# A change to a kernel

A Trainium2 kernel in Tile. Each change is traced through the code before it is run; then its result is given, and at the end why.

## The inputs

From the reference program:

~~~python
D_MODEL = 2048
BATCH = 1
SEQ = 256
DEPTH = 1
GRID_W = 64
N_MEM = 256
HEAD_DIM = 128
NA_HEADS = 8
NA_WIN_ROWS = 8
NA_WIN_COLS = 16
SG_GROUPS = 4
SG_CHUNK = 128
MEM_HEADS = 4
D_NA = NA_HEADS * HEAD_DIM
D_SG = SG_GROUPS * HEAD_DIM
D_MEM = MEM_HEADS * HEAD_DIM
D_MIX = D_NA + D_SG + D_MEM
D_IN = 3 * D_NA + 2 * D_SG + D_MEM
D_FF = 5632
EPS = 1e-6
NEG_INF = -1e30
kernel_name = "hybrid_natten_gmlp_memxattn_macaron"
_drawn_inputs = setup_inputs
def setup_inputs(seed: int = 0) -> dict:
    key = jax.random.key(seed)
    ks = jax.random.split(key, 32)
    L = DEPTH
    def nrm(k, shape, scale):
        return jax.random.normal(k, shape, jnp.float32) * scale
    def gain(k, shape):
        return 1.0 + 0.05 * jax.random.normal(k, shape, jnp.float32)
    return {
        "x": nrm(ks[0], (BATCH, SEQ, D_MODEL), 1.0),
        "mem": nrm(ks[1], (BATCH, N_MEM, D_MODEL), 1.0),
        "ffn1_norm_pre": gain(ks[2], (L, D_MODEL)),
        "ffn1_w_gate_up": nrm(ks[3], (L, D_MODEL, 2 * D_FF), D_MODEL ** -0.5),
        "ffn1_w_down": nrm(ks[4], (L, D_FF, D_MODEL), D_FF ** -0.5),
        "ffn1_norm_post": gain(ks[5], (L, D_MODEL)),
        "mix_norm_pre": gain(ks[6], (L, D_MODEL)),
        "mem_norm": gain(ks[7], (L, D_MODEL)),
        "w_in": nrm(ks[8], (L, D_MODEL, D_IN), D_MODEL ** -0.5),
        "w_mem_kv": nrm(ks[9], (L, D_MODEL, 2 * D_MEM), D_MODEL ** -0.5),
        "na_rpb": nrm(ks[10], (L, NA_HEADS, 2 * NA_WIN_ROWS - 1, 2 * NA_WIN_COLS - 1), 0.1),
        "sg_ln_gain": gain(ks[11], (L, SG_GROUPS, HEAD_DIM)),
        "sg_ln_bias": nrm(ks[12], (L, SG_GROUPS, HEAD_DIM), 0.02),
        "sg_w_spatial": nrm(ks[13], (L, SG_GROUPS, SG_CHUNK, SG_CHUNK), SG_CHUNK ** -0.5),
        "sg_b_spatial": nrm(ks[14], (L, SG_GROUPS, SG_CHUNK), 0.02),
        "out_norm_na": gain(ks[15], (L, D_NA)),
        "out_norm_sg": gain(ks[16], (L, D_SG)),
        "out_norm_mem": gain(ks[17], (L, D_MEM)),
        "w_out": nrm(ks[18], (L, D_MIX, D_MODEL), D_MIX ** -0.5),
        "mix_norm_post": gain(ks[19], (L, D_MODEL)),
        "ffn2_norm_pre": gain(ks[20], (L, D_MODEL)),
        "ffn2_w_gate_up": nrm(ks[21], (L, D_MODEL, 2 * D_FF), D_MODEL ** -0.5),
        "ffn2_w_down": nrm(ks[22], (L, D_FF, D_MODEL), D_FF ** -0.5),
        "ffn2_norm_post": gain(ks[23], (L, D_MODEL)),
        "final_norm": gain(ks[24], (L, D_MODEL)),
    }
def setup_inputs(seed=0):
    import zlib
    import numpy as np
    out = dict(_drawn_inputs(seed))
    spreads = {}
    factors = {'sg_ln_gain': 3.228,
     'sg_ln_bias': 8.0,
     'sg_b_spatial': 8.0,
     'out_norm_sg': 3.215,
     'out_norm_mem': 3.365,
     'ffn2_norm_post': 3.634}
    for name, (base, spread) in spreads.items():
        noise = np.random.default_rng([zlib.crc32(name.encode()), seed]).standard_normal(out[name].shape)
        drawn = base * np.exp(spread * noise) if base else spread * noise
        out[name] = __import__('jax').numpy.asarray(drawn.astype(out[name].dtype))
    for name, factor in factors.items():
        out[name] = (out[name] * factor).astype(out[name].dtype)
    return out
~~~

## The kernel

This version passes the check below.

~~~python
import bisect
from contextlib import ExitStack
import concourse.bass as bass
import concourse.tile as tile
from concourse import mybir
from concourse.masks import make_identity
from concourse._compat import with_exitstack
F32 = mybir.dt.float32
F32R = mybir.dt.float32r
AF = mybir.ActivationFunctionType
ALU = mybir.AluOpType
AX = mybir.AxisListType
ET = mybir.EngineType
P = 128
T = 256
NT = T // P
D = 2048
FF = 5632
CH = 512
KG = 4
EPS = 1e-6
WARM = 9
TURN = 16
NA_H = 8
SG_G = 4
MEM_H = 4
HD = 128
D_NA = NA_H * HD
D_SG = SG_G * HD
D_MEM = MEM_H * HD
SCALE = HD ** -0.5
GELU_A = 0.7978845608028654
GELU_B = GELU_A * 0.044715
C_F1, C_MIX, C_MEM, C_F2, C_OUT, C_BS, C_MH = 0, 16, 32, 48, 64, 80, 84
N_COLS = 88
@with_exitstack
def encoder_layer(ctx: ExitStack, tc: tile.TileContext, x, xt, mem, memt, f1_gu, f1_dn, f2_gu, f2_dn, w_in, w_kv, w_out,
                  cols, bias, ws_t, rows, out):
    nc = tc.nc
    PS = bass.MemoryType.PSUM
    const = ctx.enter_context(tc.tile_pool(name="const", bufs=1))
    res = ctx.enter_context(tc.tile_pool(name="res", bufs=1))
    actp = ctx.enter_context(tc.tile_pool(name="actp", bufs=8))
    wraw = ctx.enter_context(tc.tile_pool(name="wraw", bufs=3))
    wsp = ctx.enter_context(tc.tile_pool(name="wsp", bufs=4))
    tmp = ctx.enter_context(tc.tile_pool(name="tmp", bufs=7))
    rowp = ctx.enter_context(tc.tile_pool(name="rowp", bufs=1))
    small = ctx.enter_context(tc.tile_pool(name="small", bufs=4))
    scratch = ctx.enter_context(tc.tile_pool(name="scratch", bufs=2, space=bass.MemoryType.DRAM))
    psum = ctx.enter_context(tc.tile_pool(name="psum", bufs=8, space=PS))
    ctx.enter_context(tc.manual_schedule(engines={ET.PE, ET.SP}))
    ident = const.tile([P, P], F32, name="ident")
    make_identity(nc, ident)
    ones = const.tile([P, P], F32, name="ones")
    nc.gpsimd.memset(ones, 1.0)
    col = const.tile([P, N_COLS], F32, name="col")
    mhalf = col[:, C_MH:C_MH + 4]
    H = res.tile([P, NT, D], F32, name="H")
    nc.scalar.dma_start(out=col, in_=cols)
    warm = tmp.tile([P, CH], F32, name="warm", tag="junk", bufs=1)
    nc.scalar.activation(out=warm[:, 0:1], in_=ones[:, 0:1], func=AF.Tanh)
    warm_ps = psum.tile([P, CH], F32, name="warm_ps", tag="ps")
    for i in range(WARM):
        nc.tensor.matmul(warm_ps[:, 0:P], lhsT=ones, rhs=ones, start=True, stop=True)
    side = []
    step = [0]
    def later(delay, fn, makes=None, t=None):
        bisect.insort(side, (step[0] + delay, fn, makes, t), key=lambda e: e[0])
    def run_side(pair=None, t=None):
        n = sum(1 for e in side if e[0] <= step[0])
        if pair is not None:
            for i, e in enumerate(side):
                if e[2] is pair and (t is None or e[3] is None or e[3] == t):
                    n = max(n, i + 1)
        for _ in range(n):
            side.pop(0)[1]()
    def run_all():
        while side:
            side.pop(0)[1]()
    def rsqrt_mean(ss, n, k=1, mul=1.0):
        s = 1.0 / (mul * mul)
        v = small.tile([P, k], F32, name="rv", tag=f"rv{k}")
        nc.vector.tensor_scalar(out=v, in0=ss, scalar1=s / n, scalar2=s * EPS, op0=ALU.mult, op1=ALU.add)
        r = small.tile([P, k], F32, name="rr", tag=f"rsq{k}", bufs=8)
        nc.gpsimd.tensor_tensor(out=r, in0=v, in1=mhalf[:, 0:k], op=ALU.pow)
        return r
    def sum_cols(parts):
        s = small.tile([P, 1], F32, name="ssum")
        nc.vector.reduce_sum(out=s, in_=parts, axis=AX.X)
        return s
    def square_sums(srcs):
        parts = small.tile([P, len(srcs)], F32, name="ssp", tag=f"ssp{len(srcs)}")
        for i, s in enumerate(srcs):
            square(s, parts[:, i:i + 1])
        return parts
    def square(src, acc):
        junk = tmp.tile([P, CH], F32, name="junk", tag="junk", bufs=1)
        nc.scalar.activation(out=junk, in_=src, func=AF.Square, accum_out=acc)
    def act_pair(name):
        hi = actp.tile([P, KG, T], F32R, name=f"h_{name}", tag="ahi")
        lo = actp.tile([P, KG, T], F32R, name=f"l_{name}", tag="alo")
        return hi, lo
    def split_out(src, hi, lo, scale=None):
        if scale is None:
            nc.scalar.copy(out=hi, in_=src)
            nc.vector.tensor_tensor(out=lo, in0=src, in1=hi.bitcast(F32), op=ALU.subtract)
        else:
            nc.scalar.activation(out=hi, in_=src, func=AF.Copy, scale=scale)
            nc.vector.scalar_tensor_tensor(out=lo, in0=src, scalar=scale, in1=hi.bitcast(F32),
                                           op0=ALU.mult, op1=ALU.subtract)
    def transpose4(src, t, pair, gcol=None, eng=None):
        pt = psum.tile([P, KG, P], F32, name="pt", tag="ps")
        for j in range(KG):
            nc.tensor.transpose(out=pt[:, j, :], in_=src[:, j * P:(j + 1) * P], identity=ident)
        hi, lo = pair
        ts = slice(t * P, (t + 1) * P)
        if gcol is not None:
            v = tmp.tile([P, CH], F32, name="tg", tag="tmp").rearrange("p (j n) -> p j n", j=KG)
            if eng is nc.scalar:
                for j in range(KG):
                    nc.scalar.activation(out=v[:, j, :], in_=pt[:, j, :], func=AF.Copy,
                                         scale=col[:, gcol + j:gcol + j + 1])
            else:
                nc.vector.tensor_tensor(out=v, in0=pt, in1=col[:, gcol:gcol + KG].unsqueeze(2).to_broadcast([P, KG, P]),
                                        op=ALU.mult)
            pt = v
        split_out(pt, hi[:, :, ts], lo[:, :, ts])
    def turn(b, c, srcs, pair):
        B = P // KG
        for t in range(NT):
            nc.vector.transpose(out=b[:, t, :], in_=srcs[t])
        d = scratch.tile([P, NT, CH], F32, name="blkd", tag="blkd")
        nc.gpsimd.dma_start(out=d, in_=b)
        for q in range(KG):
            nc.gpsimd.dma_start(out=c[q * B:(q + 1) * B].rearrange("i t (a c) -> i t a c", a=KG),
                                in_=d[:, :, q * P:(q + 1) * P].rearrange("(a i) t c -> i t a c", a=KG))
        def split(t):
            v = c[:, t, :].rearrange("p (a k j) -> p k a j", a=KG, k=KG)
            hi, lo = [x[:, :, t * P:(t + 1) * P].rearrange("p k (a j) -> p k a j", a=KG) for x in pair]
            split_out(v, hi, lo)
        return split
    def load_T(src, q, pair, gcol, half, eng, r=None):
        hi, lo = pair
        raw = tmp.tile([P, CH], F32, name="rawT", tag="tmp").rearrange("p (j n) -> p j n", j=2)
        eng.dma_start(out=raw, in_=src[2 * q + half])
        for j in range(2):
            kt = 2 * half + j
            g = col[:, gcol + q * KG + kt:gcol + q * KG + kt + 1]
            if r is None:
                split_out(raw[:, j, :], hi[:, kt, :], lo[:, kt, :], g)
            else:
                nc.vector.scalar_tensor_tensor(out=raw[:, j, :], in0=raw[:, j, :], scalar=g, in1=r, op0=ALU.mult,
                                               op1=ALU.mult)
        if r is not None:
            split_out(raw, hi[:, 2 * half:2 * half + 2, :], lo[:, 2 * half:2 * half + 2, :])
    def load_unit(w, k0, nk, c0, fine=False):
        raw = wraw.tile([P, KG, CH], F32, name="raw", tag="raw")
        src = w[c0 // CH, k0 // KG][:, k0 % KG:k0 % KG + nk, :]
        for j in range(0, nk, 1 if fine else nk):
            e = j + 1 if fine else nk
            nc.sync.dma_start(out=raw[:, j:e, :], in_=src[:, j:e, :])
        got = []
        for j in range(0, nk, 2):
            hi = wsp.tile([P, 2, CH], F32R, name="whi", tag="whi")
            lo = wsp.tile([P, 2, CH], F32R, name="wlo", tag="wlo")
            for i in range(0, 2, 1 if fine else 2):
                a, b = slice(i, i + 1 if fine else 2), slice(j + i, j + i + 1 if fine else j + 2)
                nc.scalar.copy(out=hi[:, a, :], in_=raw[:, b, :])
                nc.vector.tensor_tensor(out=lo[:, a, :], in0=raw[:, b, :], in1=hi[:, a, :].bitcast(F32), op=ALU.subtract)
            got.append((hi, lo))
        return got
    def mm_unit(ps, t, pair, half, w, first, last):
        hi, lo = pair
        whi, wlo = w
        ts = slice(t * P, (t + 1) * P)
        for j in range(2):
            kt = 2 * half + j
            f, l = first and j == 0, last and j == 1
            nc.tensor.matmul(ps, lhsT=hi[:, kt, ts], rhs=whi[:, j, :], start=f, stop=False)
            nc.tensor.matmul(ps, lhsT=hi[:, kt, ts], rhs=wlo[:, j, :], start=False, stop=False)
            nc.tensor.matmul(ps, lhsT=lo[:, kt, ts], rhs=whi[:, j, :], start=False, stop=l)
    def gemm(pairs, w, k0, c0, skew_in=False, skew_out=False, feed=None, nk=KG, done=None):
        ps = [psum.tile([P, CH], F32, name=f"pg{t}", tag="ps") for t in range(NT)]
        n = 2 * len(pairs)
        units = []
        order = [(u, t) for u in range(n) for t in range(NT)]
        S = min(4, n)
        if skew_in:
            order = [(u, t) for t in range(NT) for u in range(S)] + [(u, t) for u, t in order if u >= S]
        if skew_out:
            order = [(u, t) for u, t in order if u < n - S] + [(u, t) for t in range(NT) for u in range(n - S, n)]
        for u, t in order:
            while len(units) <= u:
                if feed:
                    feed(len(units))
                units += load_unit(w, k0 + 2 * len(units), nk, c0, nk < KG and len(units) < 2)
            run_side(pairs[u // 2], t)
            mm_unit(ps[t], t, pairs[u // 2], u % 2, units[u], u == 0, u == n - 1)
            if done and u == n - 1:
                done(t, ps[t])
            step[0] += 1
            run_side()
        return ps
    def gemm_pair(pairs, w, k0, cols, done):
        ps = [[psum.tile([P, CH], F32, name=f"pg{t}", tag="ps") for t in range(NT)] for _ in cols]
        n = 2 * len(pairs)
        for us in (range(0, n - 2, 2), range(n - 2, n, 2)):
            for g, c0 in enumerate(cols):
                for u0 in us:
                    for u, unit in enumerate(load_unit(w, k0 + 2 * u0, KG, c0), u0):
                        for t in range(NT):
                            run_side(pairs[u // 2], t)
                            mm_unit(ps[g][t], t, pairs[u // 2], u % 2, unit, u == 0, u == n - 1)
                            if u == n - 1:
                                done(g, t, ps[g][t])
                            step[0] += 1
                            run_side()
    def gemm_T(pairs, w, c0, done):
        ps = [psum.tile([P, CH], F32, name=f"pT{h}", tag="ps")[:, 0:T] for h in range(4)]
        n = 2 * len(pairs)
        units = []
        order = [(u, h) for u in range(n - 2) for h in range(4)] + [(u, h) for h in range(4) for u in (n - 2, n - 1)]
        for i, (u, h) in enumerate(order):
            while len(units) <= u:
                units += load_unit(w, 2 * len(units), KG, c0)
            pair = pairs[u // 2]
            run_side(pair)
            hi, lo = pair
            whi, wlo = units[u]
            hs = slice(h * P, (h + 1) * P)
            for j in range(2):
                kt = 2 * (u % 2) + j
                f, l = u == 0 and j == 0, u == n - 1 and j == 1
                nc.tensor.matmul(ps[h], lhsT=whi[:, j, hs], rhs=hi[:, kt, :], start=f, stop=False)
                nc.tensor.matmul(ps[h], lhsT=whi[:, j, hs], rhs=lo[:, kt, :], start=False, stop=False)
                nc.tensor.matmul(ps[h], lhsT=wlo[:, j, hs], rhs=hi[:, kt, :], start=False, stop=l)
            if u == n - 1:
                done(h, ps[h])
            if i % 2:
                step[0] += 1
                run_side()
    def token_rows(name):
        return [res.tile([P, D], F32, name=f"{name}{t}", tag=f"F{t}") for t in range(NT)]
    def row_bcast(i, n=D, off=0, pool=None, tag="row", eng=None):
        g = (pool or rowp).tile([P, n], F32, name="grow", tag=tag)
        (eng or nc.scalar).dma_start(out=g, in_=rows[i:i + 1, off:off + n].to_broadcast([P, n]))
        return g
    def row_scale(src):
        return [rsqrt_mean(sum_cols(square_sums([src[:, t, q * CH:(q + 1) * CH] for q in range(4)])), D)
                for t in range(NT)]
    def ffn(trn, xT, w_gu, w_dn, F, on_last, feeds=None, beside_down=None):
        half_r, rr = [], []
        n_ch = FF // CH
        parts = [range(0, 4), range(4, 8), range(8, 11)]
        for ip, part in enumerate(parts):
            aT = []
            for c in part:
                feed_g, feed_u = feeds if c == 0 and feeds else (None, None)
                g = gemm(xT, w_gu, 0, c * CH, skew_in=(c == 0 and not feeds), feed=feed_g, nk=2 if feed_g else KG)
                u = None
                if feed_u:
                    u = gemm(xT, w_gu, 0, FF + c * CH, feed=feed_u)
                if c == 0:
                    for r in row_scale(H):
                        a = small.tile([P, 1], F32, name="half_r", bufs=4)
                        b = small.tile([P, 1], F32, name="rr2", bufs=4)
                        nc.vector.tensor_scalar_mul(a, r, 0.5)
                        nc.vector.tensor_tensor(out=b, in0=a, in1=r, op=ALU.mult)
                        half_r.append(a)
                        rr.append(b)
                s = []
                for t in range(NT):
                    th = tmp.tile([P, CH], F32, name="th", tag="tmp")
                    nc.scalar.activation(out=th, in_=g[t], func=AF.Tanh, scale=half_r[t])
                    nc.vector.scalar_tensor_tensor(out=th, in0=th, scalar=1.0, in1=g[t], op0=ALU.add, op1=ALU.mult)
                    s.append(th)
                u = u or gemm(xT, w_gu, 0, FF + c * CH)
                pair = act_pair("aT")
                for t in range(NT):
                    nc.vector.scalar_tensor_tensor(out=s[t], in0=s[t], scalar=rr[t], in1=u[t], op0=ALU.mult,
                                                   op1=ALU.mult)
                split = turn(*[trn.tile([P, NT, CH], F32, name=n, tag=n) for n in ("blk", "trn")], s, pair)
                for t in range(NT):
                    later(8 + t, lambda split=split, t=t: split(t), pair, t)
                aT.append(pair)
            last = ip == len(parts) - 1
            def done(oc, t, d):
                f = F[t][:, oc * CH:(oc + 1) * CH]
                def add():
                    nc.vector.tensor_tensor(out=f, in0=f, in1=d, op=ALU.add)
                if ip == 0:
                    nc.scalar.copy(out=f, in_=d)
                elif not last:
                    add()
                else:
                    on_last(oc, t, f, add)
            gemm_pair(aT, w_dn, part[0] * KG, (0, CH), done)
            if beside_down:
                beside_down(ip, 0)
                beside_down(ip, 1)
            for oc in (2, 3):
                gemm(aT, w_dn, part[0] * KG, oc * CH, skew_out=last and oc == 3,
                     done=lambda t, d, oc=oc: done(oc, t, d))
                if beside_down:
                    beside_down(ip, oc)
    class PostNorm:
        def __init__(self, row, mul, eng=None):
            self.g = row_bcast(row, eng=eng)
            self.mul = mul
            self.r, self.f = {}, {}
            self.parts = [small.tile([P, 4], F32, name="pp", tag="pp") for _ in range(NT)]
        def piece(self, oc, t, f, dst=None):
            square(f, self.parts[t][:, oc:oc + 1])
            self.f[t, oc] = f if dst is None else dst
            nc.vector.tensor_tensor(out=self.f[t, oc], in0=f, in1=self.g[:, oc * CH:(oc + 1) * CH], op=ALU.mult)
        def finish(self, t):
            self.factor(t)
            for q in range(4):
                self.update(t, q)
        def factor(self, t):
            self.r[t] = rsqrt_mean(sum_cols(self.parts[t]), D, mul=self.mul)
        def update(self, t, q):
            c = slice(q * CH, (q + 1) * CH)
            nc.vector.scalar_tensor_tensor(out=H[:, t, c], in0=self.f[t, q], scalar=self.r[t], in1=H[:, t, c],
                                           op0=ALU.mult, op1=ALU.add)
    F = token_rows("F")
    xT = [act_pair("xT") for _ in range(4)]
    def first_xT(u):
        load_T(xt, u // 2, xT[u // 2], C_F1, u % 2, nc.sync)
    def first_rows(u):
        if u in (2, 4):
            t = u // 2 - 1
            for q in range(4):
                c = slice(q * CH, (q + 1) * CH)
                nc.sync.dma_start(out=H[:, t, c], in_=x[t * P:(t + 1) * P, c])
        elif u == 6:
            post.append(PostNorm(0, 0.5, nc.sync))
    post = []
    memT = []
    r_mem = res.tile([P, T], F32, name="r_mem")
    def mem_rows():
        for t in range(NT):
            m = []
            for c in range(4):
                m.append(tmp.tile([P, CH], F32, name="memrow", tag="tmp"))
                nc.scalar.dma_start(out=m[c], in_=mem[t * P:(t + 1) * P, c * CH:(c + 1) * CH])
            r = rsqrt_mean(sum_cols(square_sums(m)), D)
            dg = tmp.tile([P, CH], F32, name="dg", tag="tmp")[:, 0:P]
            nc.vector.tensor_scalar_mul(dg, ident, r)
            def spread(dg=dg, t=t):
                ps = psum.tile([P, CH], F32, name="ps_d", tag="ps")[:, 0:P]
                nc.tensor.matmul(ps, lhsT=ones, rhs=dg, start=True, stop=True)
                nc.scalar.copy(out=r_mem[:, t * P:(t + 1) * P], in_=ps)
            later(8, spread)
    def memory_T(ip, oc):
        if (ip, oc) == (1, 0):
            mem_rows()
        if ip == 2:
            memT.append(act_pair("mT"))
            for half in range(2):
                load_T(memt, oc, memT[oc], C_MEM, half, nc.scalar, r_mem)
    with tc.tile_pool(name="trn1", bufs=1) as trn:
        ffn(trn, xT, f1_gu, f1_dn, F, lambda oc, t, f, add: (add(), post[0].piece(oc, t, f)), feeds=(first_xT, first_rows),
            beside_down=memory_T)
    for t in range(NT):
        post[0].finish(t)
    with ExitStack() as mctx:
        mx = mctx.enter_context(tc.tile_pool(name="mx", bufs=1))
        Z = res.tile([P, D], F32, name="Z", tag="F0").rearrange("p (i t n) -> p i t n", i=2, t=NT)
        zu, zv = Z[:, 0], Z[:, 1]
        tb = res.tile([P, D], F32, name="tb", tag="F1").rearrange("p (i t n) -> p i t n", i=2, t=NT)
        wsT = mx.tile([P, SG_G, P], F32, name="wsT")
        nc.scalar.dma_start(out=wsT, in_=ws_t)
        ln = row_bcast(4)
        ln_g, ln_b = ln[:, 0:CH], ln[:, CH:2 * CH]
        hT = [act_pair("hT") for _ in range(4)]
        for t in range(NT):
            r = rsqrt_mean(sum_cols(square_sums([H[:, t, q * CH:(q + 1) * CH] for q in range(4)])), D)
            for q in range(4):
                def norm(t=t, q=q, r=r):
                    hn = tmp.tile([P, CH], F32, name="hn", tag="tmp")
                    nc.vector.tensor_scalar_mul(hn, H[:, t, q * CH:(q + 1) * CH], r)
                    later(2, lambda: transpose4(hn, t, hT[q], C_MIX + q * KG), hT[q], t)
                later(8 + 5 * t + q, norm)
        def head_pair(name):
            return [mx.tile([P, 4, T], F32R, name=f"{name}{i}", tag=f"{name}{i}") for i in range(2)]
        def heads(pairs, w, c0, name):
            hi, lo = head_pair(name)
            ps = gemm(pairs, w, 0, c0)
            split = turn(tb[:, 0], tb[:, 1], ps, (hi, lo))
            for t in range(NT):
                later(TURN - 2 + t, lambda t=t: split(t))
            return hi, lo
        def heads_T(pairs, w, c0, name):
            if name == "q":
                q1 = res.tile([P, 2, 4, T], F32R, name="q1", tag="F1")
                hi, lo = q1[:, 0], q1[:, 1]
            else:
                hi, lo = head_pair(name)
            gemm_T(pairs, w, c0, lambda h, ps: split_out(ps, hi[:, h, :], lo[:, h, :]))
            return hi, lo
        def values(pairs, w, c0, name):
            hi, lo = [mx.tile([P, NT, CH], F32R, name=f"{name}{i}", tag=f"{name}{i}") for i in range(2)]
            gemm(pairs, w, 0, c0, done=lambda t, ps: split_out(ps, hi[:, t, :], lo[:, t, :]))
            return hi, lo
        def mm3(ps, a, b, first=True, last=True):
            nc.tensor.matmul(ps, lhsT=a[0], rhs=b[0], start=first, stop=False)
            nc.tensor.matmul(ps, lhsT=a[0], rhs=b[1], start=False, stop=False)
            nc.tensor.matmul(ps, lhsT=a[1], rhs=b[0], start=False, stop=last)
        yT = [act_pair("yT") for _ in range(4)]
        def attend(q, k, v, h, b, acc, first, done=None):
            hh = h % 4
            state = {}
            def load_bias():
                if b is not None:
                    state["b"] = tmp.tile([P, CH], F32, name="bt", tag="tmp").rearrange("p (t k) -> p t k", t=NT)
                    nc.scalar.dma_start(out=state["b"], in_=b)
            def scores():
                ps = psum.tile([P, CH], F32, name="ps_s", tag="ps").rearrange("p (t k) -> p t k", t=NT)
                for t in range(NT):
                    mm3(ps[:, t, :], [a[:, hh, t * P:(t + 1) * P] for a in q], [a[:, hh, :] for a in k])
                s = tmp.tile([P, CH], F32, name="s", tag="tmp").rearrange("p (t k) -> p t k", t=NT)
                nm = small.tile([P, NT], F32, name="nm")
                if b is not None:
                    nc.vector.scalar_tensor_tensor(out=s, in0=ps, scalar=SCALE, in1=state["b"], op0=ALU.mult, op1=ALU.add)
                    src, scale = s, 1.0
                else:
                    src, scale = ps, SCALE
                nc.vector.tensor_reduce(out=nm, in_=src, axis=AX.X, op=ALU.max, negate=True)
                if b is None:
                    nc.vector.tensor_scalar_mul(nm, nm, SCALE)
                l = small.tile([P, NT], F32, name="l")
                for t in range(NT):
                    nc.scalar.activation(out=s[:, t, :], in_=src[:, t, :], func=AF.Exp, bias=nm[:, t:t + 1],
                                         scale=scale, accum_out=l[:, t:t + 1])
                rl = small.tile([P, NT], F32, name="rl")
                nc.vector.reciprocal(out=rl, in_=l)
                for t in range(NT):
                    nc.vector.tensor_scalar_mul(s[:, t, :], s[:, t, :], rl[:, t:t + 1])
                state["s"] = s
            def flip():
                s = state["s"]
                pp = psum.tile([P, CH], F32, name="ps_p", tag="ps").rearrange("p (t k) -> p t k", t=NT)
                for t in range(NT):
                    for kt in range(NT):
                        nc.tensor.transpose(out=pp[:, kt, t * P:(t + 1) * P], in_=s[:, t, kt * P:(kt + 1) * P],
                                            identity=ident)
                p = [tmp.tile([P, NT, T], F32R, name=f"p{i}", tag="tmp") for i in range(2)]
                split_out(pp, *p)
                state["p"] = p
            def mix():
                p = state["p"]
                po = psum.tile([P, CH], F32, name="ps_o", tag="ps")[:, 0:T]
                for kt in range(NT):
                    mm3(po, [a[:, kt, hh * P:(hh + 1) * P] for a in v], [a[:, kt, :] for a in p], kt == 0, kt == NT - 1)
                hi, lo = yT[h // 4]
                split_out(po, hi[:, hh, :], lo[:, hh, :], col[:, C_OUT + h:C_OUT + h + 1])
                if first:
                    nc.scalar.square(out=acc, in_=po)
                else:
                    sq = tmp.tile([P, CH], F32, name="sq", tag="tmp")[:, 0:T]
                    nc.scalar.square(out=sq, in_=po)
                    nc.vector.tensor_tensor(out=acc, in0=acc, in1=sq, op=ALU.add)
                if done:
                    done()
            return load_bias, scores, flip, mix
        def attend_all(heads, y, gap, h0, wait=0):
            for i, hd in enumerate(heads):
                for at, fn in zip((0, 3, 10, 14 - (h0 > 3)), hd):
                    later(wait + at + gap * i, fn, y)
        def token_sums(acc, n, r):
            ps = psum.tile([P, CH], F32, name="ps_r", tag="ps")[:, 0:NT]
            for t in range(NT):
                nc.tensor.matmul(ps[:, t:t + 1], lhsT=acc[:, t * P:(t + 1) * P], rhs=ones[:, 0:1], start=True, stop=True)
            r.append(rsqrt_mean(ps, n, NT))
        km = heads(memT, w_kv, 0, "k")
        vm = values(memT, w_kv, CH, "v")
        qm = heads(hT, w_in, 3 * D_NA + 2 * D_SG, "q")
        acc_m = mx.tile([P, T], F32, name="acc_m", tag="acc")
        r_m, r_n = [], []
        attend_all([attend(qm, km, vm, 12 + h, None, acc_m, h == 0) for h in range(MEM_H)], yT[3], 7, 0, TURN - 2)
        later(TURN + 38, lambda: token_sums(acc_m, D_MEM, r_m), yT[3])
        def gelu(ps, dst):
            z = tmp.tile([P, CH], F32, name="z", tag="tmp")
            w = tmp.tile([P, CH], F32, name="zw", tag="tmp")
            nc.scalar.activation(out=w, in_=ps, func=AF.Square)
            nc.vector.tensor_scalar(out=w, in0=w, scalar1=2 * GELU_B, scalar2=2 * GELU_A, op0=ALU.mult, op1=ALU.add)
            nc.scalar.activation(out=z, in_=ps, func=AF.Copy, scale=0.5)
            nc.vector.tensor_tensor(out=w, in0=w, in1=z, op=ALU.mult)
            nc.scalar.activation(out=w, in_=w, func=AF.Tanh)
            nc.vector.scalar_tensor_tensor(out=dst, in0=w, scalar=1.0, in1=z, op0=ALU.add, op1=ALU.mult)
        def gate(t):
            st = small.tile([P, SG_G, nc.vector.BN_STATS_DIM], F32, name="st")
            mv = small.tile([P, SG_G, nc.vector.BN_AGGR_DIM], F32, name="mv")
            for g in range(SG_G):
                nc.vector.bn_stats(out=st[:, g, :], in_=zv[:, t, g * P:(g + 1) * P])
                nc.vector.bn_aggr(out=mv[:, g, :], in_=st[:, g, :])
            rs = small.tile([P, SG_G], F32, name="rs")
            nc.vector.tensor_scalar_add(rs, mv[:, :, 1], EPS)
            nc.gpsimd.tensor_tensor(out=rs, in0=rs, in1=mhalf[:, 0:SG_G], op=ALU.pow)
            vn = tmp.tile([P, CH], F32, name="vn", tag="tmp")
            for g in range(SG_G):
                c = slice(g * P, (g + 1) * P)
                nc.vector.tensor_scalar(out=vn[:, c], in0=zv[:, t, c], scalar1=mv[:, g, 0:1], scalar2=rs[:, g:g + 1],
                                        op0=ALU.subtract, op1=ALU.mult)
            nc.vector.tensor_tensor(out=vn, in0=vn, in1=ln_g, op=ALU.mult)
            nc.vector.tensor_tensor(out=vn, in0=vn, in1=ln_b, op=ALU.add)
            def mix():
                pm = psum.tile([P, CH], F32, name="ps_m", tag="ps")
                for g in range(SG_G):
                    c = slice(g * P, (g + 1) * P)
                    nc.tensor.matmul(pm[:, c], lhsT=wsT[:, g, :], rhs=vn[:, c], start=True, stop=True)
                y = tmp.tile([P, CH], F32, name="ysg", tag="tmp")
                for g in range(SG_G):
                    c = slice(g * P, (g + 1) * P)
                    nc.vector.scalar_tensor_tensor(out=y[:, c], in0=pm[:, c], scalar=col[:, C_BS + g:C_BS + g + 1],
                                                   in1=zu[:, t, c], op0=ALU.add, op1=ALU.mult)
                r = rsqrt_mean(square_sums([y]), D_SG)
                nc.vector.tensor_scalar_mul(y, y, r)
                later(8, lambda: transpose4(y, t, yT[2], C_OUT + 8), yT[2])
            later(6 + 2 * t, mix, yT[2])
        def gate_value(t, ps):
            gelu(ps, zv[:, t, :])
        def gate_input(t, ps):
            gelu(ps, zu[:, t, :])
            gate(t)
        gemm(hT, w_in, 0, 3 * D_NA + D_SG, done=gate_value)
        acc_n = mx.tile([P, T], F32, name="acc_n", tag="acc")
        q = heads(hT, w_in, 0, "q")
        gemm(hT, w_in, 0, 3 * D_NA, done=gate_input)
        k = heads(hT, w_in, D_NA, "k")
        v = values(hT, w_in, 2 * D_NA, "v")
        for hf in range(2):
            if hf:
                q = heads_T(hT, w_in, CH, "q")
                v = values(hT, w_in, 2 * D_NA + CH, "v")
                k = heads_T(hT, w_in, D_NA + CH, "k")
            attend_all([attend(q, k, v, hf * 4 + hh, bias[hf * 4 + hh].rearrange("(t p) k -> p t k", p=P), acc_n,
                               hf + hh == 0) for hh in range(4)], yT[hf], 6 - hf, 4 * hf)
        M = token_rows("M")
        post2 = PostNorm(1, 1.0)
        for oc in range(4):
            c = slice(oc * CH, (oc + 1) * CH)
            def from_mem(t, ps):
                nc.scalar.activation(out=M[t][:, c], in_=ps, func=AF.Copy, scale=r_m[0][:, t:t + 1])
            def from_gate(t, ps):
                nc.vector.tensor_tensor(out=M[t][:, c], in0=M[t][:, c], in1=ps, op=ALU.add)
            gemm(yT[3:4], w_out, 12, oc * CH, done=from_mem)
            gemm(yT[2:3], w_out, 8, oc * CH, done=from_gate)
        run_all()
        token_sums(acc_n, D_NA, r_n)
        xT = [act_pair("xT") for _ in range(4)]
        for oc in range(4):
            c = slice(oc * CH, (oc + 1) * CH)
            def done(t, pn):
                nc.vector.scalar_tensor_tensor(out=M[t][:, c], in0=pn, scalar=r_n[0][:, t:t + 1], in1=M[t][:, c],
                                               op0=ALU.mult, op1=ALU.add)
                post2.piece(oc, t, M[t][:, c])
                if oc == 3:
                    post2.finish(t)
                    for q in range(4):
                        later(4 + q, lambda t=t, q=q: transpose4(H[:, t, q * CH:(q + 1) * CH], t, xT[q], C_F2 + q * KG,
                                                                    nc.scalar if t == 0 or q % 2 else None),
                              xT[q], t)
            gemm(yT[0:2], w_out, 0, oc * CH, skew_out=oc == 3, done=done)
    F2 = token_rows("F2")
    with tc.tile_pool(name="fin", bufs=1) as fin, tc.tile_pool(name="trn2", bufs=1) as trn:
        post3 = PostNorm(2, 0.5)
        g_fin = row_bcast(3, D, 0, fin, "gfin")
        o = [[F2[t][:, q * CH:(q + 1) * CH] for q in range(3)] + [fin.tile([P, CH], F32, name="o", tag=f"o{t}")]
             for t in range(NT)]
        def gain(t, q):
            c = slice(q * CH, (q + 1) * CH)
            nc.vector.tensor_tensor(out=o[t][q], in0=H[:, t, c], in1=g_fin[:, c], op=ALU.mult)
        def update(t):
            sums[t] = small.tile([P, 4], F32, name="fs", tag="ssp4")
            for q in range(4):
                post3.update(t, q)
                square(H[:, t, q * CH:(q + 1) * CH], sums[t][:, q:q + 1])
        def factor(t):
            rf[t] = rsqrt_mean(sum_cols(sums[t]), D)
        def store(t, q, eng):
            if eng is nc.vector:
                nc.vector.tensor_scalar_mul(o[t][q], o[t][q], rf[t])
            else:
                nc.scalar.activation(out=o[t][q], in_=o[t][q], func=AF.Copy, scale=rf[t])
            nc.sync.dma_start(out=out[t * P:(t + 1) * P, q * CH:(q + 1) * CH], in_=o[t][q])
        def final(oc, t, f, add):
            if oc < 3:
                add()
                post3.piece(oc, t, f)
            elif t == 0:
                ends.enter_context(tc.manual_schedule(engines={ET.DVE, ET.Activation, ET.Pool}))
                add()
                post3.piece(oc, t, f, o[t][3])
                post3.factor(0)
                update(0)
            else:
                add()
                post3.piece(oc, t, f, o[t][3])
                post3.factor(1)
                factor(0)
                gain(0, 0)
                gain(0, 1)
                store(0, 0, nc.scalar)
                store(0, 1, nc.scalar)
                update(1)
                gain(0, 2)
                store(0, 2, nc.scalar)
                gain(0, 3)
                gain(1, 0)
                store(0, 3, nc.scalar)
                factor(1)
                gain(1, 1)
                gain(1, 2)
                store(1, 0, nc.vector)
                store(1, 1, nc.scalar)
                gain(1, 3)
                store(1, 3, nc.vector)
                store(1, 2, nc.scalar)
        sums, rf = {}, {}
        with ExitStack() as ends:
            ffn(trn, xT, f2_gu, f2_dn, F2, final)
def _layout(inp):
    import numpy as np
    a = {k: np.asarray(v) for k, v in inp.items()}
    def colsof(v):
        return np.ascontiguousarray(v.reshape(-1, P).T)
    cols = np.concatenate([colsof(a["ffn1_norm_pre"][0]), colsof(a["mix_norm_pre"][0]), colsof(a["mem_norm"][0]),
                           colsof(a["ffn2_norm_pre"][0]), colsof(a["out_norm_na"][0]), colsof(a["out_norm_sg"][0]),
                           colsof(a["out_norm_mem"][0]), a["sg_b_spatial"][0].T,
                           np.full((P, 4), -0.5, np.float32)], axis=1)
    rows = np.zeros((5, D), np.float32)
    rows[0], rows[1], rows[2] = a["ffn1_norm_post"][0], a["mix_norm_post"][0], a["ffn2_norm_post"][0]
    rows[3] = a["final_norm"][0]
    rows[4, 0:CH] = a["sg_ln_gain"][0].reshape(-1)
    rows[4, CH:2 * CH] = a["sg_ln_bias"][0].reshape(-1)
    R, W, WR, WC = 4, 64, 8, 16
    r, c = np.divmod(np.arange(T), W)
    start = np.clip(c - WC // 2, 0, W - WC)
    inside = (c[None, :] >= start[:, None]) & (c[None, :] < start[:, None] + WC)
    dr = r[None, :] - r[:, None] + WR - 1
    dc = np.clip(c[None, :] - c[:, None], -(WC - 1), WC - 1) + WC - 1
    bias = np.where(inside[None], a["na_rpb"][0][:, dr, dc], np.float32(-1e30))
    ws_t = np.ascontiguousarray(a["sg_w_spatial"][0].transpose(2, 0, 1))
    def blocks(w):
        k, n = w.shape
        return w.reshape(k // (KG * P), KG, P, n // CH, CH).transpose(3, 0, 2, 1, 4)
    def down(w):
        k, n = w.shape
        b = P // KG
        return w.reshape(k // CH, KG, KG, b, n // CH, CH).transpose(4, 0, 1, 3, 2, 5).reshape(n // CH, k // CH, P, KG, CH)
    def by_head(w, *at):
        w = w.copy()
        b = P // KG
        for c in at:
            w[:, c:c + CH] = w[:, c:c + CH].reshape(-1, KG, KG, b).transpose(0, 2, 1, 3).reshape(-1, CH)
        return w
    def turned(v):
        return v.T.reshape(D // (2 * P), 2, P, T).transpose(0, 2, 1, 3)
    return {
        "x": a["x"][0], "xt": turned(a["x"][0]), "mem": a["mem"][0], "memt": turned(a["mem"][0]),
        "f1_gu": blocks(a["ffn1_w_gate_up"][0]), "f1_dn": down(a["ffn1_w_down"][0]),
        "f2_gu": blocks(a["ffn2_w_gate_up"][0]), "f2_dn": down(a["ffn2_w_down"][0]),
        "w_in": blocks(by_head(a["w_in"][0], 0, D_NA, 3 * D_NA + 2 * D_SG)),
        "w_kv": blocks(by_head(a["w_mem_kv"][0], 0)), "w_out": blocks(a["w_out"][0]),
        "cols": cols, "bias": bias, "ws_t": ws_t, "rows": rows,
    }
def kernel(**inputs):
    import numpy as np
    import concourse.bacc as bacc
    from concourse.bass_utils import run_bass_kernel_spmd as run
    nc = bacc.Bacc("TRN2", target_bir_lowering=False, num_devices=1)
    arrays, args = {}, []
    for name, a in _layout(inputs).items():
        a = np.ascontiguousarray(a)
        arrays[f"in_{name}"] = a
        args.append(nc.dram_tensor(f"in_{name}", a.shape, mybir.dt.from_np(a.dtype), kind="ExternalInput").ap())
    args.append(nc.dram_tensor("out", (T, D), F32, kind="ExternalOutput").ap())
    with tile.TileContext(nc) as tc:
        encoder_layer(tc, *args)
    r = run(nc, [arrays], core_ids=[0])
    return r.results[0]["out"].reshape(1, T, D)
~~~

## The check

Each version is built for the chip and then run in the instruction-level simulator with its race detector on. The run must end, and the outputs must be finite and agree with the reference within bounds. A version can fail by a data race, a semaphore race, a deadlock, NaN or inf, wrong values, a read of memory that it has not written, or a refusal by the build. The simulator fills memory that was never written with NaN and refuses most reads of bytes that still belong to an earlier tile. Tile gives a tile its slot at its first write; tiles of one tag take their slots in the order in which the code first writes them, while other ready work may be reordered; a deadlock over slots is found when the kernel is built.

## Change 1, to the kernel above

~~~diff
--- before.py
+++ after.py
@@ -19,7 +19,7 @@
 CH = 512
 KG = 4
 EPS = 1e-6
-WARM = 9
+WARM = 10
 TURN = 16
 NA_H = 8
 SG_G = 4
@@ -153,22 +153,18 @@
                                                op1=ALU.mult)
         if r is not None:
             split_out(raw, hi[:, 2 * half:2 * half + 2, :], lo[:, 2 * half:2 * half + 2, :])
-    def load_unit(w, k0, nk, c0, fine=False):
+    def split_unit(raw, n=2):
+        hi = wsp.tile([P, 2, CH], F32R, name="whi", tag="whi")
+        lo = wsp.tile([P, 2, CH], F32R, name="wlo", tag="wlo")
+        for i in range(0, 2, n):
+            a = slice(i, i + n)
+            nc.scalar.copy(out=hi[:, a, :], in_=raw[:, a, :])
+            nc.vector.tensor_tensor(out=lo[:, a, :], in0=raw[:, a, :], in1=hi[:, a, :].bitcast(F32), op=ALU.subtract)
+        return hi, lo
+    def load_units(w, k0, c0):
         raw = wraw.tile([P, KG, CH], F32, name="raw", tag="raw")
-        src = w[c0 // CH, k0 // KG][:, k0 % KG:k0 % KG + nk, :]
-        for j in range(0, nk, 1 if fine else nk):
-            e = j + 1 if fine else nk
-            nc.sync.dma_start(out=raw[:, j:e, :], in_=src[:, j:e, :])
-        got = []
-        for j in range(0, nk, 2):
-            hi = wsp.tile([P, 2, CH], F32R, name="whi", tag="whi")
-            lo = wsp.tile([P, 2, CH], F32R, name="wlo", tag="wlo")
-            for i in range(0, 2, 1 if fine else 2):
-                a, b = slice(i, i + 1 if fine else 2), slice(j + i, j + i + 1 if fine else j + 2)
-                nc.scalar.copy(out=hi[:, a, :], in_=raw[:, b, :])
-                nc.vector.tensor_tensor(out=lo[:, a, :], in0=raw[:, b, :], in1=hi[:, a, :].bitcast(F32), op=ALU.subtract)
-            got.append((hi, lo))
-        return got
+        nc.sync.dma_start(out=raw, in_=w[c0 // CH, k0 // KG])
+        return [split_unit(raw[:, j:j + 2, :]) for j in (0, 2)]
     def mm_unit(ps, t, pair, half, w, first, last):
         hi, lo = pair
         whi, wlo = w
@@ -179,7 +175,33 @@
             nc.tensor.matmul(ps, lhsT=hi[:, kt, ts], rhs=whi[:, j, :], start=f, stop=False)
             nc.tensor.matmul(ps, lhsT=hi[:, kt, ts], rhs=wlo[:, j, :], start=False, stop=False)
             nc.tensor.matmul(ps, lhsT=lo[:, kt, ts], rhs=whi[:, j, :], start=False, stop=l)
-    def gemm(pairs, w, k0, c0, skew_in=False, skew_out=False, feed=None, nk=KG, done=None):
+    def first_gemm(pairs, w, c0, feed):
+        ps = [psum.tile([P, CH], F32, name=f"pg{t}", tag="ps") for t in range(NT)]
+        n = 2 * len(pairs)
+        for u in range(n):
+            feed(u)
+            if u % 2 == 0:
+                raw = wraw.tile([P, KG, CH], F32, name="raw", tag="raw")
+            k = 1 if u < 2 else 2
+            for j in range(2 * (u % 2), 2 * (u % 2) + 2, k):
+                nc.sync.dma_start(out=raw[:, j:j + k, :], in_=w[c0 // CH, u // 2][:, j:j + k, :])
+            unit = split_unit(raw[:, 2 * (u % 2):2 * (u % 2) + 2, :], k)
+            if u < 2:
+                whi, wlo = unit
+                for j in range(2):
+                    hi, lo = [x[:, 2 * u + j, :] for x in pairs[0]]
+                    for t in range(NT):
+                        ts = slice(t * P, (t + 1) * P)
+                        nc.tensor.matmul(ps[t], lhsT=hi[:, ts], rhs=whi[:, j, :], start=u + j == 0, stop=False)
+                        nc.tensor.matmul(ps[t], lhsT=lo[:, ts], rhs=whi[:, j, :], start=False, stop=False)
+                    for t in range(NT):
+                        nc.tensor.matmul(ps[t], lhsT=hi[:, t * P:(t + 1) * P], rhs=wlo[:, j, :], start=False, stop=False)
+            else:
+                for t in range(NT):
+                    mm_unit(ps[t], t, pairs[u // 2], u % 2, unit, False, u == n - 1)
+                    step[0] += 1
+        return ps
+    def gemm(pairs, w, k0, c0, skew_in=False, skew_out=False, feed=None, done=None):
         ps = [psum.tile([P, CH], F32, name=f"pg{t}", tag="ps") for t in range(NT)]
         n = 2 * len(pairs)
         units = []
@@ -193,7 +215,7 @@
             while len(units) <= u:
                 if feed:
                     feed(len(units))
-                units += load_unit(w, k0 + 2 * len(units), nk, c0, nk < KG and len(units) < 2)
+                units += load_units(w, k0 + 2 * len(units), c0)
             run_side(pairs[u // 2], t)
             mm_unit(ps[t], t, pairs[u // 2], u % 2, units[u], u == 0, u == n - 1)
             if done and u == n - 1:
@@ -207,7 +229,7 @@
         for us in (range(0, n - 2, 2), range(n - 2, n, 2)):
             for g, c0 in enumerate(cols):
                 for u0 in us:
-                    for u, unit in enumerate(load_unit(w, k0 + 2 * u0, KG, c0), u0):
+                    for u, unit in enumerate(load_units(w, k0 + 2 * u0, c0), u0):
                         for t in range(NT):
                             run_side(pairs[u // 2], t)
                             mm_unit(ps[g][t], t, pairs[u // 2], u % 2, unit, u == 0, u == n - 1)
@@ -222,7 +244,7 @@
         order = [(u, h) for u in range(n - 2) for h in range(4)] + [(u, h) for h in range(4) for u in (n - 2, n - 1)]
         for i, (u, h) in enumerate(order):
             while len(units) <= u:
-                units += load_unit(w, 2 * len(units), KG, c0)
+                units += load_units(w, 2 * len(units), c0)
             pair = pairs[u // 2]
             run_side(pair)
             hi, lo = pair
@@ -255,11 +277,12 @@
         for ip, part in enumerate(parts):
             aT = []
             for c in part:
-                feed_g, feed_u = feeds if c == 0 and feeds else (None, None)
-                g = gemm(xT, w_gu, 0, c * CH, skew_in=(c == 0 and not feeds), feed=feed_g, nk=2 if feed_g else KG)
                 u = None
-                if feed_u:
-                    u = gemm(xT, w_gu, 0, FF + c * CH, feed=feed_u)
+                if feeds and c == 0:
+                    g = first_gemm(xT, w_gu, 0, feeds[0])
+                    u = gemm(xT, w_gu, 0, FF, feed=feeds[1])
+                else:
+                    g = gemm(xT, w_gu, 0, c * CH, skew_in=c == 0, feed=feeds[c + 1] if feeds and c + 1 < len(feeds) else None)
                 if c == 0:
                     for r in row_scale(H):
                         a = small.tile([P, 1], F32, name="half_r", bufs=4)
@@ -327,13 +350,15 @@
     xT = [act_pair("xT") for _ in range(4)]
     def first_xT(u):
         load_T(xt, u // 2, xT[u // 2], C_F1, u % 2, nc.sync)
+    def rows_of_x(*qs):
+        for i in qs:
+            t, q = divmod(i, 4)
+            c = slice(q * CH, (q + 1) * CH)
+            nc.sync.dma_start(out=H[:, t, c], in_=x[t * P:(t + 1) * P, c])
     def first_rows(u):
-        if u in (2, 4):
-            t = u // 2 - 1
-            for q in range(4):
-                c = slice(q * CH, (q + 1) * CH)
-                nc.sync.dma_start(out=H[:, t, c], in_=x[t * P:(t + 1) * P, c])
-        elif u == 6:
+        rows_of_x(*{2: (0,), 4: (1, 2, 3), 6: (4, 5, 6, 7)}.get(u, ()))
+    def gain_row(u):
+        if u == 4:
             post.append(PostNorm(0, 0.5, nc.sync))
     post = []
     memT = []
@@ -360,7 +385,7 @@
             for half in range(2):
                 load_T(memt, oc, memT[oc], C_MEM, half, nc.scalar, r_mem)
     with tc.tile_pool(name="trn1", bufs=1) as trn:
-        ffn(trn, xT, f1_gu, f1_dn, F, lambda oc, t, f, add: (add(), post[0].piece(oc, t, f)), feeds=(first_xT, first_rows),
+        ffn(trn, xT, f1_gu, f1_dn, F, lambda oc, t, f, add: (add(), post[0].piece(oc, t, f)), feeds=(first_xT, first_rows, gain_row),
             beside_down=memory_T)
     for t in range(NT):
         post[0].finish(t)
@@ -370,7 +395,7 @@
         zu, zv = Z[:, 0], Z[:, 1]
         tb = res.tile([P, D], F32, name="tb", tag="F1").rearrange("p (i t n) -> p i t n", i=2, t=NT)
         wsT = mx.tile([P, SG_G, P], F32, name="wsT")
-        nc.scalar.dma_start(out=wsT, in_=ws_t)
+        nc.sync.dma_start(out=wsT, in_=ws_t)
         ln = row_bcast(4)
         ln_g, ln_b = ln[:, 0:CH], ln[:, CH:2 * CH]
         hT = [act_pair("hT") for _ in range(4)]
~~~

### Trace

1. The diff, hunk by hunk.
- `WARM` 9 to 10: one more fp32 matmul into `warm_ps`.
- `load_unit` becomes `split_unit` (tags `whi`, `wlo`) and `load_units` (tag `raw`, one whole DMA).
- New `first_gemm`: two PSUM tiles of tag `ps`, with tags `raw`, `whi`, `wlo`.
- `gemm` loses `nk`; `gemm`, `gemm_pair` and `gemm_T` call `load_units`.
- `ffn` dispatches `first_gemm` and passes `feeds[c + 1]`.
- `first_rows` is regrouped through `rows_of_x`; `PostNorm(0, ...)` moves to `gain_row`.
- `feeds` gains a third entry.
- `wsT` is loaded from `nc.sync` in place of `nc.scalar`.

2. Warm-up. The tenth matmul has `start=True, stop=True`, the same operands and the same bank. Nothing reads `warm_ps`, and all ten run on one PE queue. The extra trip changes time only.

3. `load_units`: does dropping `k0 % KG` pick wrong rows? It reads `w[c0 // CH, k0 // KG]` whole. Callers pass `k0 + 2 * len(units)`, with bases 0, 8, 12, 16 or 32, all multiples of 4. Each call now adds two units, so `len(units)` is 0, 2, 4, 6 and the k argument rises by 4. In `gemm_pair`, `u0` steps by 2 from 0 and from n-2, with n 8 or 6, so it is even. Every remainder is 0. The views passed to `split_unit` are raw[:, 0:2] and raw[:, 2:4], in unit order.

4. `split_unit` with n=2: `range(0, 2, 2)` gives one trip, slice(0, 2), and fills both rows of `hi` and `lo`. With n=1 the slices are 0:1 and 1:2. Again both rows are filled. ScalarE writes F32R in SBUF, then VectorE reads it bitcast, both legal SBUF operands. Tile tracks the dependency between them.

5. `first_gemm`, trip u=0: `feed(0)` is `first_xT(0)`, which fills `xT[0]` rows kt 0 and 1 of hi and lo. `raw` is created, k=1, and DMAs fill rows 0 and 1 from `w[0, 0]`. For j=0 the operand is `x[:, 0, :]`; for j=1, `x[:, 1, :]`. Each is [128, 256], cut by `ts` to 128 columns. The comprehension's `x` is local, so the kernel argument stays intact.
Trip u=1: the same `raw`, rows 2 and 3, split from 2:4; hi index 2*1+j gives 2 and 3, just written by `first_xT(1)`.
Trip u=2: new `raw`, k=2, `range(0, 2, 2)`, source `w[0, 1]` rows 0:2, pair 1 half 0.
Trip u=7: `w[0, 3]` rows 2:4, pair 3 half 1.
All K tiles 0 to 15 appear once, and each gets hi*whi, lo*whi and hi*wlo.

6. Do the accumulation flags break with the interleaved order? `start=u + j == 0` parses as (u+j)==0. It is true only at u=0, j=0, on the first matmul into each `ps[t]`. At u=1, j=0 the sum is 1, so it is false. The two groups are separate 2 KiB tiles, each padded to its own bank, and the Trainium skill's PSUM page confines a first-matmul clear to the bank it writes. Thus the start of ps[1] leaves ps[0]'s bits alone. In `mm_unit`, `first` is False and `stop` comes at u=7, j=1, on the last matmul for each t. The rest accumulate.

7. Slots in `first_gemm`. The `raw` tiles are made at u=0, 2, 4, 6 with `bufs=3`; the fourth waits for the splits of units 0 and 1. Those need only earlier SP loads and free `whi`/`wlo` slots. With 4 slots, unit 4 waits for unit 0's matmuls, which come earlier on PE and need only `xT[0]` and unit 0. `rawT` uses 7 `tmp` slots; the eighth waits for the first one's splits, which need `col`, loaded on the scalar queue. No wait points to something later on SP or PE. PSUM demand is warm, g and u: five of eight banks.

8. Side work: `first_gemm` never calls `run_side` and advances `step` by 12 rather than 16. Is a pending entry skipped? The first `later` in code order comes from `turn` splits in the c=0 body, after this gemm. The list is empty, and later delays are relative to `step[0]`.

9. Dispatch in `ffn`. With feeds and c=0: `first_gemm(xT, w_gu, 0, feeds[0])`, then the up gemm at FF with `feeds[1]`. At c=1, 2 < 3 selects `feeds[2]`, which is `gain_row`; at c=2, 3 < 3 is false. In the second ffn `feeds` is None, so feed is None and `skew_in` holds at c=0, needing units 0 to 3 live in 4 slots. Unit 4 is made after both t halves of PE work on 0 to 3 are emitted. `u = u or gemm(...)` keeps the nonempty list.

10. Is all of H loaded before `row_scale(H)`? The up gemm calls feed at 0, 2, 4, 6. The dictionary gives (0,), (1,2,3), (4,5,6,7). `divmod(i, 4)` yields t=0 q=0..3 and t=1 q=0..3, all eight blocks. `row_scale` follows in code, so its squares wait on those DMAs.

11. Is `post[0]` present when used? `gain_row` sees 0, 2, 4, 6 in c=1's gate gemm and appends once at 4. The first use is `on_last`, in part 2. The row DMA takes the first `row` slot, free at that point, so SP does not stall on it. The `pp` tag has 4 buffers for its two tiles.

12. `wsT` on SP is the place where a queue order might close a cycle. SP is manually ordered, and `mx` may reuse bytes of the closed `trn1`, so this DMA can wait for the last users of `blk` and `trn`, holding the `w_kv` loads behind it. Those users are the turn of c=10 and its splits. The splits were emitted no later than `run_side(pairs[u // 2], t)` in the first down gemm of part 2. Their inputs come from matmuls whose weights precede on SP, and from Pool DMAs. None needs a later SP entry. `wsT` is read in `mix` as lhsT, with a tracked dependency on the DMA; source and shape [128, 4, 128] are unchanged.

13. Leftover names: no printed call still uses `load_unit`, `nk=` or `fine`. Tile sizes and pools are unchanged.

14. Weighing. No fault survived. The riskiest new access is the hand-interleaved accumulation in `first_gemm`, closed by `start=u + j == 0` over two banks. Next is the `wsT` load in SP's fixed order, closed by all `trn1` users being emitted earlier. The altered first sum differs only in fp32 rounding. The forecast is that this version passes, with a small residual risk in slot order.

Verdict before the run: it passes the check (chance of passing: 93 in 100).

### Result

The version passed the check. It also gave the right result on a Trainium2 chip.

## Why change 1 passed

A near version read memory that it had not written, or went out of bounds:

~~~text
RuntimeError: Attempt to read data for sbuf tensor H_94 (id: 9) accessed memory that's uninitialized
~~~

From that version to this one:

~~~diff
--- before.py
+++ after.py
@@ -357,8 +357,5 @@
             nc.sync.dma_start(out=H[:, t, c], in_=x[t * P:(t + 1) * P, c])
     def first_rows(u):
-        rows_of_x(*{4: (0, 1, 2), 6: (3, 4, 5)}.get(u, ()))
-    def next_rows(u):
-        if u == 0:
-            rows_of_x(6, 7)
+        rows_of_x(*{2: (0,), 4: (1, 2, 3), 6: (4, 5, 6, 7)}.get(u, ()))
     def gain_row(u):
         if u == 4:
@@ -389,5 +386,5 @@
                 load_T(memt, oc, memT[oc], C_MEM, half, nc.scalar, r_mem)
     with tc.tile_pool(name="trn1", bufs=1) as trn:
-        ffn(trn, xT, f1_gu, f1_dn, F, lambda oc, t, f, add: (add(), post[0].piece(oc, t, f)), feeds=(first_xT, first_rows, next_rows, gain_row),
+        ffn(trn, xT, f1_gu, f1_dn, F, lambda oc, t, f, add: (add(), post[0].piece(oc, t, f)), feeds=(first_xT, first_rows, gain_row),
             beside_down=memory_T)
     for t in range(NT):
~~~

The easiest place to break is the spreading of the `H` loads over later gemms. `row_scale(H)` stands in the `c == 0` body, after `u = gemm(xT, w_gu, 0, FF, feed=feeds[1])`, and squares all eight blocks `H[:, t, q]`. All eight must therefore be written by feeds that end with that gemm.

Here `{2: (0,), 4: (1, 2, 3), 6: (4, 5, 6, 7)}` runs at u = 0, 2, 4, 6 of that gemm and issues 1 + 3 + 4 = 8 loads.

The near version's `first_rows` issued only blocks 0 to 5. Blocks 6 and 7, that is t = 1 with q = 2 and 3, sat in `next_rows`. That was `feeds[2]`, which `feeds[c + 1]` selects at c = 1, after `row_scale(H)` in program order. Tile orders a read behind writes already traced, so nothing made the squares wait for a load written later. The message names `H_94` as uninitialized. It does not name the block or the reader; likely it is the square of block 6.

The deciding rule, that a read must follow its write in the code, comes from the code order and the stated check, and the message agrees with it.

The trace in hindsight. Step 10 decided it: it counted all eight blocks through `divmod(i, 4)` and placed `row_scale` after them, which is exactly what the near version lacked. Step 9 supplied the other half, that `feeds[2]` first runs at c = 1.

Recounts agree: 6 units by 2 gives the 12 steps of step 8, and five `ps` banks stand in step 7.

The simulator pass settles the slot-order doubts of steps 7 and 12 for the build; the separate chip run gave the right result too.

To carry over. When loads of a resident tile are spread over feed callbacks of successive gemms, list every block with the gemm that issues it, and check that the whole set is issued before the first reader in program order, here `row_scale(H)` at `c == 0`.
